# A change to a kernel

A Trainium2 kernel in raw Bass. Each change is traced through the code before it is run; then its result is given, and at the end why.

## The inputs

From the reference program:

~~~python
D_MODEL = 1024
BATCH = 1
SEQ = 256
DEPTH = 1
N_META = 16
D_MIX = 2 * D_MODEL
EPS = 1e-6
HG_WIDTH = D_MIX // 2
HG_DK = 128
HG_HEADS = HG_WIDTH // 128
HG_DV = HG_WIDTH // HG_HEADS
HG_KEY = HG_HEADS * HG_DK
HG_CHUNK = 16
M2_WIDTH = D_MIX - HG_WIDTH
M2_HEADDIM = 64
M2_HEADS = M2_WIDTH // M2_HEADDIM
M2_STATE = 128
M2_GROUPS = 2
M2_HPG = M2_HEADS // M2_GROUPS
M2_GN = M2_GROUPS * M2_STATE
M2_XBC = M2_WIDTH + 2 * M2_GN
M2_CONV = 4
M2_CHUNK = 64
DT_MIN = 1e-3
DT_MAX = 1e-1
D_FF = 2816
FFN_CONV = 3
PROJ_SIZES = (HG_KEY, HG_KEY, HG_WIDTH, HG_WIDTH, M2_WIDTH, M2_XBC, M2_HEADS)
D_PROJ = sum(PROJ_SIZES)
PROJ_SPLITS = tuple(int(v) for v in np.cumsum(PROJ_SIZES)[:-1])
HEAD_DIM = 64
N_ATT_HEADS = 6
N_KV_GROUPS = 2
ATT_WIDTH = N_ATT_HEADS * HEAD_DIM
KV_WIDTH = N_KV_GROUPS * HEAD_DIM
N_IDX_HEADS = 8
IDX_DIM = 32
TOPK_MAX = 256
Q_BLOCK = 128
CONV_CHANNELS = 384
SHORT_CONV_K = 3
N_CROSS_HEADS = 4
CROSS_WIDTH = N_CROSS_HEADS * HEAD_DIM
MEM_LEN = 256
def setup_inputs(seed=0):
    out = dict(first_inputs(seed))
    for name, value in second_inputs(seed + 1).items():
        if name != "x":
            out[name + "_2"] = value
    return out
def setup_inputs(seed=0):
    import zlib
    import numpy as np
    out = dict(_drawn_inputs(seed))
    spreads = {}
    factors = {'hg_lb_logits': 6.203,
     'ffn_conv_b': 2.864,
     'b_gate_2': 8.0,
     'g_mem_2': 8.0,
     'g_ffn_2': 4.085,
     'g_final_2': 2.729}
    for name, (base, spread) in spreads.items():
        noise = np.random.default_rng([zlib.crc32(name.encode()), seed]).standard_normal(out[name].shape)
        drawn = base * np.exp(spread * noise) if base else spread * noise
        out[name] = jnp.asarray(drawn.astype(out[name].dtype))
    for name, factor in factors.items():
        out[name] = (out[name] * factor).astype(out[name].dtype)
    return out
~~~

## The kernel

This version passes the check below. Parts that the changes do not touch are left out, as marked.

~~~python
from contextlib import ExitStack
from dataclasses import dataclass
import numpy as np
P = 128
D = 1024
KD = D // P
META, SEQ = 16, 256
T1 = META + SEQ
T2 = SEQ
SKIP = META - 2
T1F = T1 - SKIP
FF = 2816
MF = FF // P
HEADS = 8
CHUNK = 16
NCH = T1 // CHUNK
WIN = 2 * CHUNK
M2H = 16
EPS = 1e-6
TOPK = 64
IDX_HEADS = 8
ROT_A, ROT_I = 8, 4
THETA = 500000.0
FILL = -3.0e38
TAKEN = -3.4e38
PENALTY = -1.0e30
NB = T2 // P
C_Q, C_F, C_I, C_G, C_Z, C_X, C_B, C_C, C_DT = 0, 1024, 2048, 3072, 4096, 5120, 6144, 6400, 6656
C2_Q, C2_K, C2_V, C2_QI, C2_KI, C2_WI, C2_BG, C2_CG, C2_U, C2_QC, C2_GATE = (
    0, 384, 512, 640, 896, 928, 936, 1320, 1704, 2088, 2344)
VEC_PARTS = [("norm1", 8), ("hg_norm", 8), ("m2_conv", 48), ("m2_conv_b", 12), ("m2_norm", 8), ("m2_d", 8),
             ("norm2", 8), ("final1", 8), ("f1_conv", 132), ("f1_conv_b", 44), ("lb", 16), ("b_gate", 24),
             ("short", 9), ("g_mix", 8), ("g_mem", 8), ("g_ffn", 8), ("f2_conv", 132), ("g_final", 8)]
VEC, NVEC = {}, 0
# ... lines 35 to 37 left out
CON_PARTS = [("ident", P), ("ones", T1), ("reset", 2 * T1), ("eps", 1),
             ("rot_a", P), ("rot_i", P), ("cos_a", T2), ("sin_a", T2), ("cos_i", T2), ("sin_i", T2)]
CON, NCON = {}, 0
# ... lines 41 to 44 left out
NRAW, NSPLIT, SLAB = 4, 3, 2048
NSQ = 3
STAT = 7
BLOCKS = [(0, T1, P), (T1, T1 - P, P), (2 * T1 - P, T1 - 2 * P, T1 - 2 * P)]
# ... lines 49 to 84 left out
def columns(w, c, n, k0=0, nk=KD):
    return w[k0 * P:(k0 + nk) * P, c:c + n].rearrange("(k p) n -> p k n", p=P)
def make_slabs(A):
    slabs = []
    def add(w, col, tiles, x, tokens, nk=KD, wk0=0, first=True, last=True):
        width = sum(m for _, _, m in tiles)
        c0, parts = 0, []
        for kind, arg, m in tiles:
            parts.append((kind, arg, c0, m))
            c0 += m
        slabs.append(Slab(len(slabs), nk, width, [(0, width, columns(w, col, width, wk0, nk), 0, P)],
                          x, tokens, parts, first, last))
    def pieces(tiles, x="g"):
        c0, ps, parts = 0, [], []
        for kind, arg, m, cols in tiles:
            for off, w, col in cols:
                ps.append((c0 + off, w, columns(A["w_in_2"], col, w), 0, P))
            parts.append((kind, arg, c0, m))
            c0 += m
        slabs.append(Slab(len(slabs), KD, c0, ps, x, T2, parts))
    add(A["w_in"], C_DT, [("dt", 0, M2H)], "n1", T1)
    for p in range(4):
        for kind, col in (("f", C_F), ("q", C_Q), ("v", C_I), ("g", C_G)):
# ... lines 108 to 110 left out
    for kind, q in (("z", 0), ("z", 1), ("x", 0), ("x", 1), ("a", 0), ("z", 2), ("x", 2), ("a", 1), ("z", 3),
                    ("x", 3), ("a", 2), ("a", 3)):
# ... lines 113 to 125 left out
            def q_tile(r):
                return "q2", r, P, [(0, 64, C2_Q + 64 * r), (64, 64, C2_Q + 64 * (3 + r))]
# ... lines 128 to 154 left out
        for q in range(4):
            for k0, nk in ((0, 8), (8, 8), (16, 6)):
                add(A[down], 256 * q, [("down%d" % tag, 2 * q + i, P) for i in range(2)], "act%d.%d" % (tag, k0), T2,
                    nk=nk, wk0=k0, first=k0 == 0, last=k0 == 16)
    return slabs
def low_engine(n, half):
    return "vector" if n < 35 else "pool"
def plan(slabs):
    order, made = [], set()
    def put(*stage):
        order.append(stage)
        made.add(stage)
    background, held_back = [], []
    def later(stage, ticks=4):
        held_back.append([ticks, stage])
    def flush():
        while held_back:
            put(*held_back.pop(0)[1])
    def advance():
        for g in list(background):
            if next(g, "end") == "end":
                background.remove(g)
    def tick(steps):
        for h in list(held_back):
            h[0] -= 1
            if h[0] <= 0:
                held_back.remove(h)
                put(*h[1])
        for _ in range(steps):
            advance()
    def finish(*gens):
        for g in gens:
            while g in background:
                tick(1)
    primed, ran, turn = [0, 0], [0], [0]
    main_banks = [0, 1, 2]
    open_banks, on_bank, bank_of = {}, {}, {}
# ... lines 192 to 236 left out
    def norm_tile(name, k, parts=True, ticks=3):
        if parts:
            put("part", name, k)
        put("square", name, k)
        if k == (3 if name in ("s0", "s1") else KD - 1):
            later(("sum", name), ticks)
    def norm_finish(name):
        if ("sum", name) not in made:
            flush()
        put("fin", name)
    def after_xbc(m):
        for step in ("taps", "tanh", "out"):
            yield
            put("xbc_" + step, m)
        pads.remove(m)
    def after_z(m):
        yield
        put("z_silu", m)
    def after_ffn(tag, kind, m):
        yield
        put("f_taps", tag, kind, m)
        yield
        if kind == "gate":
            put("f_silu", tag, m)
            return
        put("f_mul", tag, m)
        yield
        put("f_high", tag, m)
        yield
        put("f_low", tag, m)
    pads, ropes = [], {}
    def read(n, i, kind, arg):
        if kind == "xbc":
            while len(pads) == 2:
                advance()
            pads.append(arg)
        if kind in ("q2", "qi", "k", "ki") and len(ropes) >= 4 and ropes[len(ropes) - 4] not in made:
            flush()
        put("read", n, i)
        made.add((kind, arg))
        if kind == "xbc":
            background.append(after_xbc(arg))
        elif kind == "z":
            background.append(after_z(arg))
        elif kind == "ob":
            norm_tile("n2", arg)
        elif kind[:-1] in ("gate", "val"):
            background.append(after_ffn(int(kind[-1]), kind[:-1], arg))
        elif kind == "down1":
            norm_tile("f", arg, parts=False)
        elif kind == "down2":
            norm_tile("o", arg, parts=False)
        elif kind == "wo":
            norm_tile("h", arg)
        elif kind in ("q2", "qi", "k", "ki"):
            ropes[len(ropes)] = ("rotate", kind, arg)
            later(("rotate", kind, arg), 7)
        elif kind == "wi":
            later(("turn_wi",))
        elif kind == "v2":
            later(("turn_v",), 7)
        elif kind == "vm" and arg == 1:
            later(("turn_vm",), 10)
# ... lines 300 to 319 left out
    def q_silu(p):
        yield
        put("q_tanh", p)
        yield
        put("q_silu", p)
# ... lines 325 to 366 left out
    def hg_pair(p):
        for j in range(2):
            yield from hg_head(2 * p + j)
    def hg_parts():
        while ("head_norm", HEADS - 1) not in made:
            yield
        for h in range(HEADS):
            put("mixA", h)
            yield
# ... lines 376 to 395 left out
    def m2_scores():
        while ("head_norm", HEADS - 1) not in made:
            yield
        for g in range(2):
            while ("xbc_out", 8 + g) not in made or ("xbc_out", 10 + g) not in made:
                yield
            for _ in range(2):
                yield
            put("cb", g)
            yield
    def m2_heads():
        def ready(h):
            m = h // 2
            return ("xbc_out", m) in made and ("cb", m // 4) in made and ("z_silu", m) in made
# ... lines 410 to 456 left out
    def mem_norm():
        for k in range(KD):
            norm_tile("m", k, ticks=12)
            for _ in range(5):
                yield
        while ("sum", "m") not in made:
            yield
        norm_finish("m")
    def between():
        norm_finish("f")
        put("final1", 0)
        for k in range(KD):
            if k + 1 < KD:
                put("final1", k + 1)
            norm_tile("g", k, ticks=50)
            yield
# ... lines 473 to 490 left out
    def attend(*units):
        active, waiting, since = [], list(units), 4
        while active or waiting:
            if waiting and since >= 4:
                active.append(waiting.pop(0))
                since = 0
            for u in list(active):
                if next(u, "end") == "end":
                    active.remove(u)
            since += 1
            yield
# ... lines 502 to 553 left out
    for kind, q in (("x", 0), ("x", 1), ("a", 0), ("z", 2), ("x", 2), ("a", 1), ("z", 3), ("x", 3), ("a", 2), ("a", 3)):
        while kind in "zx" and q >= 2 and ("m_gate", 2 * q - 3) not in made:
# ... lines 556 to 596 left out
        kind, at = stage[0], stage[1:]
# ... lines 598 to 648 left out
    def __init__(self, engine):
        self.e, self.passed = engine, {}
    def wait_ge(self, sem, value):
        if value > self.passed.get(sem.name, 0):
            self.e.wait_ge(sem, value)
            self.passed[sem.name] = value
def build_program(nc, A, out):
    from concourse import mybir
    F, R, I32 = mybir.dt.float32, mybir.dt.float32r, mybir.dt.int32
    ALU, ACT, AX = mybir.AluOpType, mybir.ActivationFunctionType, mybir.AxisListType
    MUL, ADD, SUB, MAX, MIN = ALU.mult, ALU.add, ALU.subtract, ALU.max, ALU.min
    ctx = ExitStack()
    with ctx:
        top = [(nc.sbuf_base + 63) // 64 * 64]
        LIMIT = nc.sbuf_top - 64
        def place(name, shape, dt, cursor):
            t = nc.alloc_sbuf_tensor_at(name, list(shape), dt, offset=cursor[0])
            cursor[0] += (int(np.prod(shape[1:])) * 4 + 63) // 64 * 64
            assert cursor[0] <= LIMIT, (name, cursor[0], LIMIT)
            return t
        def keep(name, shape, dt=F):
            return place(name, shape, dt, top)
# ... lines 671 to 677 left out
        H = keep("H", [P, KD, T1])
        XH, XL = keep("XH", [P, KD, T1], R), keep("XL", [P, KD, T1], R)
        SQ = keep("SQ", [P, NSQ, T1])
        ACC = keep("ACC", [P, T1])
# ... lines 682 to 684 left out
        conv_half = keep("conv_half", [P, 60])
        phase = top[0]
        def con_(name, w, rows=P):
            return con[0:rows, CON[name]:CON[name] + w]
        def vcol(name, i):
            return vec[:, VEC[name] + i:VEC[name] + i + 1]
# ... lines 691 to 694 left out
        banks = [ctx.enter_context(nc.psum_tensor(f"bank{i}", [P, 512], F)) for i in range(8)]
        cur = [phase]
# ... lines 697 to 701 left out
        kinv, kend, v_ = (place(n, [P, 2 * WP], F, cur) for n in ("hg_kinv", "hg_kend", "hg_v"))
# ... lines 703 to 708 left out
        score = [place(f"hg_score{i}", [P, T1], F, cur) for i in range(2)]
        state = place("hg_state", [P, NCH // 2, P], F, cur)
        hg_end = cur[0]
        cur = [after_outputs]
        MAH, MAL = place("MAH", [P, 8, T1], R, cur), place("MAL", [P, 8, T1], R, cur)
        MBH, MBL = place("MBH", [P, 8, T1], R, cur), place("MBL", [P, 8, T1], R, cur)
        Z_ = place("m2_Z", [P, 4, T1], F, cur)
        cur = [max(cur[0], hg_end)]
        zth = place("m2_zth", [P, T1], F, cur)
        mpad = place("m2_pad", [P, 2, T1 + 3], F, cur)
        mcv = place("m2_cv", [P, 2, T1], F, cur)
        mth = place("m2_th", [P, 2, T1], F, cur)
        BC = place("m2_BC", [P, 4, T1], F, cur)
        CBW = T1 + 144 + 16
        CBT = place("m2_CBT", [P, 2, CBW], F, cur)
        dtT = place("m2_dtT", [P, 3 * M2H], F, cur)
        nacT = place("m2_nacT", [P, 3 * M2H], F, cur)
        DT = [place(f"m2_dt{i}", [M2H, T1], F, cur) for i in range(4)]
        ac_mid = place("m2_ac_mid", [M2H, T1], R, cur)
        ac_parts, pick = place("m2_ac_parts", [80, T1], R, cur), place("m2_pick", [80, M2H], R, cur)
        over = [phase]
        SEG = [place(f"m2_SEG{i}", [P, CBW], F, c) for i, c in enumerate((over, cur))]
        MT = [place(f"m2_MT{i}", [P, CBW], F, c) for i, c in enumerate((over, cur))]
        XTOK = place("m2_XTOK", [P, 3 * P], F, over)
        X_ = place("m2_X", [P, 4, T1], F, over)
        Y_ = place("m2_Y", [P, 4, T1], F, over)
        rg = place("m2_rg", [P, T1], F, over)
        assert over[0] <= after_outputs
        cur = [phase]
        AH, AL = place("AH", [P, MF, T2], R, cur), place("AL", [P, MF, T2], R, cur)
        fcv = place("ff_cv", [P, 4, T2], F, cur)
        MEMR = place("MEMR", [P, KD, T2], F, cur)
        MEMH, MEML = place("MEMH", [P, KD, T2], R, cur), place("MEML", [P, KD, T2], R, cur)
        mem_rstd = place("mem_rstd", [P, T2], F, cur)
        MACC = place("mem_acc", [P, T2], F, cur)
        MSQ = place("mem_sq", [P, T2], F, cur)
        cur = [phase]
# ... lines 746 to 764 left out
        PT = place("PT", [P, 2, 4 * P], F, cur)
        CG = place("CG", [P, 3, T2], F, cur)
# ... lines 767 to 770 left out
        YAH, YAL = place("YAH", [P, 3, T2], R, cur), place("YAL", [P, 3, T2], R, cur)
        YCH, YCL = place("YCH", [P, 3, T2], R, cur), place("YCL", [P, 3, T2], R, cur)
        YMH, YML = place("YMH", [P, 2, T2], R, cur), place("YML", [P, 2, T2], R, cur)
        G2 = place("G2", [P, 24, T2], F, cur)
        cur = [phase]
        MG = place("MG", [P, KD, T2], F, cur)
        MGH, MGL = place("MGH", [P, KD, T2], R, cur), place("MGL", [P, KD, T2], R, cur)
        assert cur[0] <= temps_end
        def con2_(name, w):
            return con2[:, CON[name] - NCON1:CON[name] - NCON1 + w]
        slabs = make_slabs(A)
        order, bank_of = plan(slabs)
# ... lines 783 to 788 left out
        S = {name: ctx.enter_context(nc.semaphore(name)) for name in total}
        L = {name: ctx.enter_context(nc.semaphore("landed_" + name))
             for name in ("vec", "h0", "h1", "con", "mask", "heads", "mem", "con2", "out", *("raw%d" % i for i in range(NRAW)))}
        S["lb_v"], S["lb_a"], S["zeros"] = (ctx.enter_context(nc.semaphore(n)) for n in ("lb_v", "lb_a", "zeros"))
        def at(name, *stage, back=0):
            return S[name], value[(name, *stage)] - back
        tile_of = {t[:2]: (s.n, i) for s in slabs for i, t in enumerate(s.tiles) if s.last}
# ... lines 796 to 800 left out
        xbc_turn = {a: i for i, (_, a) in enumerate([t[:2] for s in slabs for t in s.tiles if t[0] == "xbc"])}
        xbc_nth = {i: a for a, i in xbc_turn.items()}
# ... lines 803 to 808 left out
        def evicted(kind, arg):
            return at("evict", "read", *tile_of[kind, arg])
        def lowered(n, half):
            return at("low_" + low_engine(n, half), "low", n, half)
        def tile_done(n, i):
            return at("tile", "mm", n, i, slabs[n].nk - 1)
        def view(t, s):
            return t[:, 0:s.nk * s.width].rearrange("p (k n) -> p k n", k=s.nk)
        def half_of(s, half):
            middle, end = (s.nk + 1) // 2 * s.width, s.nk * s.width
            return slice(0, middle) if half == 0 else slice(middle, end)
        OPERANDS = {"n1": (XH, XL, 0), "mixA": (MAH, MAL, SKIP), "mixB": (MBH, MBL, SKIP), "n2": (XH, XL, 0),
# ... lines 821 to 840 left out
        NORMS = {"n1": (T1, "norm1", ACC, D, rstd, STAT, None), "s0": (T1, None, ACC, 4 * P, rg, STAT, "n1"),
# ... lines 842 to 845 left out
        def norm_source(name, k):
            if name == "n1":
                return H[:, k, :]
            if name == "n2":
                return H[:, k, SKIP:]
            if name == "m":
                return MEMR[:, k, :]
            if name[0] == "s":
                return Y_[:, k, :]
            return H2[k]
        def norm_ready(name, k):
            if name == "n1":
                return L["h%d" % (k // 4)], 16
            if name == "m":
                return L["mem"], 16
            if name == "g":
                return at("final1", "final1", k)
            if name[0] == "s":
                return at("m_mul", "m_gate", 4 * int(name[1]) + k)
            return evicted({"n2": "ob", "f": "down1", "h": "wo", "o": "down2"}[name], k)
        def norm_last(name):
            return 3 if name[0] == "s" else KD - 1
        def adder(name):
            return "add_g" if name == "g" else "add_m" if name == "m" else "add_v"
        IN_BANKS = {"n2": (4, 5), "f": (4, STAT), "h": (4, STAT), "o": (4, STAT), "m": (5, 6)}
        def square_to(name, k):
            T, acc = NORMS[name][0], NORMS[name][2]
            if k == 0:
                return acc[:, 0:T]
            if name in IN_BANKS and k < KD - 1:
                return banks[IN_BANKS[name][k % 2]][:, 0:T]
            return MSQ[:, 0:T] if name == "m" else SQ[:, k % NSQ, 0:T]
        def square_free(name, k):
            ring = 2 if name in IN_BANKS else NSQ
            if k - ring >= 1 and not (name in IN_BANKS and k == KD - 1):
                return at(adder(name), "square", name, k - ring)
            before = NORMS[name][6]
            return at("sum", "sum", before) if before else None
        def hg_half(t, j):
            return t[:, j * T1:(j + 1) * T1]
        def chunks(t):
            return t.rearrange("p (c s) -> p c s", s=CHUNK)
        def padded(t):
            return t.rearrange("p (c s) -> p c s", s=WIN)[:, :, 0:CHUNK]
        def head_parts(h):
            p, j = divmod(h, 2)
            return p, j, kend[:, j * WP:(j + 1) * WP], v_[:, j * WP:(j + 1) * WP], qdec[p % 2][:, j * T1:(j + 1) * T1]
        def seg_halves(t):
            return t[:, 0:416], t[0:16, 416:432]
        def conv_at(kind, m):
            g, col = int(kind[-1]), m + (MF if kind[:-1] == "val" else 0)
            return g, col, "f%d_conv" % g
        def conv_shift(g, k):
            if g == 1:
                return slice(0, T2), slice(T1F - T2 - 2 + k, T1F - 2 + k)
            return slice(2 - k, T2), slice(0, T2 - 2 + k)
        def ffn_bank(g, what, m):
            return banks[bank_of[tile_of["%s%d" % (what, g), m]]]
        def bank_free(n, i):
            kind, arg = slabs[n].tiles[i][:2]
            if kind[:-1] == "gate":
                return at("f_av", "f_mul", int(kind[-1]), arg)
            if kind[:-1] == "val":
                return at("f_l", "f_low", int(kind[-1]), arg)
            if kind in ("mg1", "mg2"):
                return at("mg_v" if kind == "mg1" else "mg_l", "read", n, i)
            return at("evict", "read", n, i)
        def rope_to(kind, arg):
            return kiT[:] if kind == "ki" else kT[:] if kind == "k" else (qiT if kind == "qi" else qT)[:, arg, :]
        def unit_parts(kind, r, e, n):
            half = slice(64 * e, 64 * e + 64)
            if kind == "s":
                return half, qT[half, r, n * P:(n + 1) * P], kT[half, 0:(n + 1) * P], (n + 1) * P
            return half, qcT[half, r, n * P:(n + 1) * P], kmT[half, r, :], T2
        MUL_HALF = 0.5
# ... lines 921 to 943 left out
        def tensor_program(engine):
            pe = Engine(engine)
            def mm(o, lhsT, rhs, start, stop):
                return engine.matmul(o, lhsT, rhs, start=start, stop=stop, skip_group_check=True)
            stat_free = None
            for stage in order:
# ... lines 950 to 1066 left out
                elif kind == "head_sum":
                    pe.wait_ge(*at("head_a", "head_end", a[0]))
                    mm(banks[STAT][:, 0:T1], ones[:, 0:P], SQ[:, a[0] % NSQ, 0:T1], True, True).then_inc(S["head_sum"])
                elif kind == "cb":
                    g = a[0]
                    pe.wait_ge(*at("xout", "xbc_out", 8 + g))
                    pe.wait_ge(*at("xout", "xbc_out", 10 + g))
                    if g == 0:
                        pe.wait_ge(*at("mean_a", "head_mean", HEADS - 1, back=1))
                    else:
                        pe.wait_ge(*at("cb_v", "cb", 0))
                    for jt, (c0, w, rows) in enumerate(BLOCKS):
                        ins = mm(banks[STAT][0:rows, c0:c0 + w], BC[:, g, jt * P:jt * P + rows], BC[:, 2 + g, jt * P:jt * P + w],
                                 jt == 0, True)
                    ins.then_inc(S["cb_p"])
                elif kind == "m_spread":
                    h = a[0]
                    pe.wait_ge(*at("dt_v", "dt", 6))
                    if h:
                        pe.wait_ge(*at("m_seg", "m_seg", h - 1))
                    else:
                        pe.wait_ge(*at("head_v", "head_out", HEADS - 1, 3))
                    pe.wait_ge(*at("dt_a", "dt", 8))
                    pe.wait_ge(*at("dt_v", "dt", 8))
                    mm(banks[4][:, 0:T1], pick[:, h:h + 1].to_broadcast([80, P]), ac_parts[:], True, True
                       ).then_inc(S["m_spread"])
                elif kind == "m_xturn":
                    m = a[0]
                    pe.wait_ge(*at("xout", "xbc_out", m))
                    if m:
                        pe.wait_ge(*at("m_xcopy", "m_xcopy", m - 1))
# ... lines 1098 to 1100 left out
                elif kind == "m_out":
                    h = a[0]
                    e, M = h % 2, MT[h % 2]
                    pe.wait_ge(*at("m_decay", "m_decay", h))
                    pe.wait_ge(*at("m_xcopy", "m_xcopy", h // 2))
                    if h >= 2:
                        pe.wait_ge(*at("m_gate", "m_gate", h // 2 - 1))
                    for jt, (c0, w, rows) in enumerate(BLOCKS):
                        ins = mm(banks[5][64 * e:64 * e + 64, jt * P:T1], XTOK[0:rows, jt * P + 64 * e:jt * P + 64 * e + 64],
# ... lines 1110 to 1194 left out
        def scalar_program(engine):
            act = Engine(engine)
            def fn(o, i, func, scale=1.0, bias=0.0):
                return engine.activation(o, i, func, bias=bias, scale=scale)
# ... lines 1199 to 1204 left out
            for stage in order:
# ... lines 1206 to 1230 left out
                elif kind == "fin":
                    T, _, _, n, factor, b, _ = NORMS[a[0]]
                    act.wait_ge(*at("sum", "sum", a[0]))
                    act.wait_ge(L["con"], 16)
                    fn(lnv[:, 0:T], banks[b][:, 0:T], ACT.Ln, scale=1.0 / n, bias=eps).then_inc(S["fin"])
                    act.wait_ge(*at("fin", "fin", a[0], back=1))
                    if a[0] == "s1":
# ... lines 1238 to 1240 left out
                        act.wait_ge(*at("evict", "read", last_of[x], len(slabs[last_of[x]].tiles) - 1))
                    elif a[0] == "g":
                        act.wait_ge(*at("final1", "final1", KD - 1))
                    fn(factor[:, 0:T], lnv[:, 0:T], ACT.Exp, scale=-0.5).then_inc(S["fin"])
                elif kind == "read":
                    n, i = a
                    what, arg = slabs[n].tiles[i][:2]
                    if what == "xbc":
                        j = xbc_turn[arg] % 2
                        act.wait_ge(*at("evict", *stage))
                        act.wait_ge(S["lb_v"], 8)
                        if xbc_turn[arg] >= 2:
                            act.wait_ge(*at("xout", "xbc_out", xbc_nth[xbc_turn[arg] - 2]))
                        fn(mcv[:, j, :], mpad[:, j, 3:3 + T1], ACT.Identity, scale=conv_half[:, 36 + arg:37 + arg],
                           bias=conv_half[:, 48 + arg:49 + arg]).then_inc(S["xcv"])
                    elif what[:-1] in ("gate", "val"):
                        g, col, conv = conv_at(what, arg)
                        u = ffn_turn[what, arg]
                        act.wait_ge(*at("evict", *stage))
                        if u >= 4:
# ... lines 1261 to 1263 left out
                        if g == 1:
                            fn(o, i_, ACT.Identity, scale=w, bias=vcol("f1_conv_b", col)).then_inc(S["f_cv"])
                        else:
                            fn(o, i_, ACT.Copy, scale=w).then_inc(S["f_cv"])
                    elif what == "u":
                        act.wait_ge(*at("u_v", *stage, back=2))
                        fn(ccv[:, arg, :], cpad[:, 2:], ACT.Copy, scale=vcol("short", 6 + arg)).then_inc(S["u_a"])
                    elif what == "bg":
                        act.wait_ge(*at("bg_v", *stage))
# ... lines 1273 to 1350 left out
                elif kind == "head_root":
                    h = a[0]
                    r, before = SQ[:, h % NSQ, :], SQ[:, (h - 1) % NSQ, :]
                    act.wait_ge(*at("mean_a", "head_mean", h))
                    fn(before, before, ACT.Exp, scale=-0.5).then_inc(S["mean_a"])
                    fn(r, r, ACT.Exp, scale=-0.5).then_inc(S["mean_a"])
                elif kind == "mixA":
                    h = a[0]
                    act.wait_ge(*at("norm_v", "head_norm", HEADS - 1))
                    act.wait_ge(*at("head_p", "head_out", HEADS - 1, 6))
                    fn(MAH[:, h, :], O_all[:, h, :], ACT.Copy).then_inc(S["mix_ah"])
                elif kind == "xbc_tanh":
                    j = xbc_turn[a[0]] % 2
                    act.wait_ge(*at("xtap", "xbc_taps", a[0]))
                    fn(mth[:, j, :], mcv[:, j, :], ACT.Tanh).then_inc(S["xth"])
                elif kind == "z_silu":
                    m = a[0]
                    act.wait_ge(*evicted("z", m))
                    if m:
                        act.wait_ge(*at("zout", "z_silu", m - 1))
                    fn(zth[:], Z_[:, m % 4, :], ACT.Tanh).then_inc(S["zth"])
                elif kind == "dt" and a[0] == 0:
                    x, e, s_, d = DT
                    act.wait_ge(*at("dt_v", *stage))
                    fn(e[:], x[:], ACT.Abs).then_inc(S["dt_a"])
                    act.wait_ge(*at("dt_a", *stage, back=1))
                    fn(e[:], e[:], ACT.Exp, scale=-1.0).then_inc(S["dt_a"])
                elif kind == "dt" and a[0] == 4:
                    act.wait_ge(L["heads"], 16)
                    fn(heads16[:, 2:3], heads16[:, 1:2], ACT.Exp).then_inc(S["dt_a"])
                elif kind == "dt" and a[0] == 7:
                    act.wait_ge(*at("dt_v", "dt", 4))
                    act.wait_ge(S["zeros"], 9)
                    act.wait_ge(L["con"], 16)
                    fn(ac_parts[0:M2H, :], DT[1][:], ACT.Copy).then_inc(S["dt_a"])
                    for r in (0, 32, 64):
                        fn(pick[r:r + M2H, :], con[r:r + M2H, CON["ident"] + r:CON["ident"] + r + M2H], ACT.Copy
                           ).then_inc(S["dt_a"])
                    act.wait_ge(*at("dt_v", *stage))
                    fn(ac_mid[:], DT[2][:], ACT.Copy).then_inc(S["dt_a"])
                elif kind == "dt" and a[0] == 8:
                    act.wait_ge(*at("dt_a", "dt", 7))
                    fn(ac_parts[32:32 + M2H, :], ac_mid[:].bitcast(F), ACT.Copy).then_inc(S["dt_a"])
                elif kind == "m_xcopy":
                    m = a[0]
# ... lines 1396 to 1400 left out
                elif kind == "m_exp":
                    h = a[0]
                    act.wait_ge(*at("m_seg", "m_seg", h))
                    for part in seg_halves(SEG[h % 2]):
                        fn(part, part, ACT.Exp).then_inc(S["m_exp"])
# ... lines 1406 to 1457 left out
        def vector_program(engine):
            v = Engine(engine)
            def tt(o, x, y, op):
                return engine.tensor_tensor(o, x, y, op)
            def ts(o, x, s1, op0, s2=None, op1=None):
                return engine.tensor_scalar(o, x, s1, None, op0) if op1 is None else engine.tensor_scalar(o, x, s1, s2, op0, op1)
            def stt(o, x, s1, y, op0, op1):
                return engine.scalar_tensor_tensor(out=o, in0=x, scalar=s1, in1=y, op0=op0, op1=op1)
# ... lines 1466 to 1481 left out
            for stage in order:
# ... lines 1483 to 1582 left out
                elif kind == "head_out" and a[1] < 4:
                    h, T = a
                    for c in range(2):
# ... lines 1586 to 1591 left out
                            engine.tensor_copy(state[:, 0, :], u).then_inc(S["head_v"])
                        else:
# ... lines 1594 to 1596 left out
                            stt(state[:, n, :], state[:, n - 1, :], small[:, 16 + 8 * (h % 2) + n:17 + 8 * (h % 2) + n], u,
                                MUL, ADD).then_inc(S["head_v"])
                elif kind == "head_norm":
                    n = a[0]
                    v.wait_ge(*at("mean_a", "head_root", n | 1, back=1 - n % 2))
                    v.wait_ge(*at("head_a", "head_end", n, back=1))
                    stt(O_all[:, n, :], O_all[:, n, :], vcol("hg_norm", n), SQ[:, n % NSQ, :], MUL, MUL).then_inc(S["norm_v"])
                    v.wait_ge(*at("norm_v", *stage, back=1))
                    v.wait_ge(*at("gout", "g_silu", n))
# ... lines 1606 to 1610 left out
                elif kind == "xbc_taps":
                    m = a[0]
                    j = xbc_turn[m] % 2
                    v.wait_ge(*at("xcv", "read", *tile_of["xbc", m]))
                    for k in range(3):
                        if k:
                            v.wait_ge(*at("xtap", *stage, back=3 - k))
                        stt(mcv[:, j, :], mpad[:, j, k:k + T1], conv_half[:, 12 * k + m:12 * k + m + 1], mcv[:, j, :], MUL, ADD
                            ).then_inc(S["xtap"])
                elif kind == "xbc_out":
                    m = a[0]
                    j = xbc_turn[m] % 2
                    v.wait_ge(*at("xth", "xbc_tanh", m))
                    if 4 <= m < 8:
                        v.wait_ge(*at("m_gate", "m_gate", m - 4))
                    dest = BC[:, m - 8, :] if m >= 8 else X_[:, m % 4, :]
                    stt(dest, mth[:, j, :], 1.0, mcv[:, j, :], ADD, MUL).then_inc(S["xout"])
                elif kind == "z_silu":
                    Z = Z_[:, a[0] % 4, :]
                    v.wait_ge(*at("zth", *stage))
                    stt(Z, zth[:], 1.0, Z, ADD, MUL).then_inc(S["zout"])
                elif kind == "dt":
                    dt_step(v, a[0], tt, ts, stt)
                elif kind == "cb":
                    g = a[0]
                    v.wait_ge(*at("cb_p", *stage))
                    for to, part in zip(seg_halves(CBT[:, g, :]), seg_halves(banks[STAT])):
                        engine.tensor_copy(to, part).then_inc(S["cb_v"])
                elif kind == "m_seg":
                    h = a[0]
                    v.wait_ge(*at("m_spread", "m_spread", h))
                    v.wait_ge(*at("dt_v", "dt", 6))
                    if h >= 2:
                        v.wait_ge(*at("m_decay", "m_decay", h - 2))
                    for jt, (c0, w, rows) in enumerate(BLOCKS):
                        ts(SEG[h % 2][0:rows, c0:c0 + w], banks[4][0:rows, jt * P:T1],
                           nacT[0:rows, 16 * jt + h:16 * jt + h + 1], ADD, 0.0, MIN).then_inc(S["m_seg"])
                elif kind == "m_decay":
                    h = a[0]
                    g, M = h // 8, MT[h % 2]
                    v.wait_ge(*at("m_exp", "m_exp", h))
                    v.wait_ge(*at("cb_g", "cb", g))
                    if h >= 2:
                        v.wait_ge(*at("m_out", "m_out", h - 2))
                    for jt, (c0, w, rows) in enumerate(BLOCKS):
                        stt(M[0:rows, c0:c0 + w], SEG[h % 2][0:rows, c0:c0 + w], dtT[0:rows, 16 * jt + h:16 * jt + h + 1],
                            CBT[0:rows, g, c0:c0 + w], MUL, MUL).then_inc(S["m_decay"])
                elif kind == "m_gate":
                    m = a[0]
                    v.wait_ge(*at("m_out", "m_out", 2 * m + 1))
                    if m >= 4:
                        v.wait_ge(*at("mix_bl", "mixB", m - 4))
                    stt(Y_[:, m % 4, :], X_[:, m % 4, :], vcol("m2_d", m), banks[5][:, 0:T1], MUL, ADD).then_inc(S["m_gate"])
                elif kind == "mixB":
                    k = a[0]
                    Y = Y_[:, k % 4, :]
# ... lines 1667 to 1768 left out
        def dt_step(v, step, tt, ts, stt):
            engine = v.e
            x, e, s_, d = DT
            if step == 0:
                v.wait_ge(*evicted("dt", 0))
                v.wait_ge(L["heads"], 16)
                ts(x[:], x[:], heads16[:, 0:1], ADD).then_inc(S["dt_v"])
            elif step == 1:
                v.wait_ge(*at("dt_a", "dt", 0))
                ts(s_[:], e[:], 2.0, ADD).then_inc(S["dt_v"])
                v.wait_ge(*at("dt_v", "dt", 1, back=2))
                engine.reciprocal(s_[:], s_[:]).then_inc(S["dt_v"])
                v.wait_ge(*at("dt_v", "dt", 1, back=1))
                tt(s_[:], s_[:], e[:], MUL).then_inc(S["dt_v"])
            elif step == 2:
                v.wait_ge(*at("dt_v", "dt", 1))
                tt(e[:], s_[:], s_[:], MUL).then_inc(S["dt_v"])
            elif step == 3:
                terms = 9
                v.wait_ge(*at("dt_v", "dt", 2))
                ts(d[:], e[:], 2.0 / (2 * terms + 1), MUL).then_inc(S["dt_v"])
                for n in range(terms - 1, 0, -1):
                    v.wait_ge(*at("dt_v", "dt", 3, back=n))
                    stt(d[:], d[:], 2.0 / (2 * n + 1), e[:], ADD, MUL).then_inc(S["dt_v"])
            elif step == 4:
                v.wait_ge(*at("dt_v", "dt", 3))
                stt(d[:], d[:], 2.0, s_[:], ADD, MUL).then_inc(S["dt_v"])
                v.wait_ge(*at("dt_v", "dt", 4, back=4))
                stt(d[:], x[:], 0.0, d[:], MAX, ADD).then_inc(S["dt_v"])
                v.wait_ge(*at("dt_a", "dt", 4))
                ts(heads16[:, 3:4], heads16[:, 2:3], -1.0, MUL).then_inc(S["dt_v"])
                v.wait_ge(*at("dt_v", "dt", 4, back=2))
                ts(x[:], d[:], heads16[:, 3:4], MUL).then_inc(S["dt_v"])
                v.wait_ge(*at("dt_v", "dt", 4, back=1))
                v.wait_ge(L["con"], 16)
                engine.tensor_tensor_scan(e[:], con_("ones", T1, M2H), x[:], 0.0, MUL, ADD).then_inc(S["dt_v"])
            elif step == 6:
                v.wait_ge(*at("dt_p", "dt", 5))
                for c0, rows in ((0, P), (32, 16)):
                    w = 32 if c0 == 0 else 16
                    ts(dtT[0:rows, c0:c0 + w], banks[STAT][0:rows, c0:c0 + w], 1.0, MUL).then_inc(S["dt_v"])
                    ts(nacT[0:rows, c0:c0 + w], banks[STAT][0:rows, 48 + c0:48 + c0 + w], -1.0, MUL).then_inc(S["dt_v"])
            elif step == 7:
                v.wait_ge(*at("dt_a", "dt", 7, back=4))
                tt(s_[:], e[:], ac_parts[0:M2H, :].bitcast(F), SUB).then_inc(S["dt_v"])
            elif step == 8:
                v.wait_ge(*at("dt_a", "dt", 7))
                v.wait_ge(S["zeros"], 9)
                tt(ac_parts[64:64 + M2H, :], s_[:], ac_mid[:].bitcast(F), SUB).then_inc(S["dt_v"])
        def read(v, stage, tt, ts, stt):
            n, i = stage[1:]
            s = slabs[n]
            kind, arg = s.tiles[i][:2]
            m, T = s.tiles[i][3], s.tokens
# ... lines 1823 to 1828 left out
            if kind == "dt":
                tt(DT[0][:], bank, factor, MUL).then_inc(S["evict"])
            elif kind == "f":
                p, j = divmod(arg, 2)
                if p:
                    v.wait_ge(*at("gate_x", "gates", p - 1, 6, back=1))
                tt(hg_half(f_, j), bank, factor, MUL).then_inc(S["evict"])
            elif kind == "q":
                p, j = divmod(arg, 2)
                if p:
                    v.wait_ge(*at("gate_v", "gates", p - 1, 5, back=1))
                stt(hg_half(q_, j), bank, 0.5, factor, MUL, MUL).then_inc(S["evict"])
            elif kind == "v":
                v.wait_ge(S["zeros"], 3)
                if arg >= 2:
                    v.wait_ge(*at("head_p", "head_scores", arg - 2))
                tt(padded(v_[:, arg % 2 * WP:(arg % 2 + 1) * WP]), chunks(bank), chunks(factor), MUL).then_inc(S["evict"])
            elif kind == "g":
                stt(G_all[:, arg, :], bank, 0.5, factor, MUL, MUL).then_inc(S["evict"])
            elif kind == "xbc":
                j = xbc_turn[arg] % 2
                v.wait_ge(S["zeros"], 7)
                if xbc_turn[arg] >= 2:
                    v.wait_ge(*at("xout", "xbc_out", xbc_nth[xbc_turn[arg] - 2]))
                tt(mpad[:, j, 3:3 + T1], bank, factor, MUL).then_inc(S["evict"])
            elif kind == "z":
                if arg >= 4:
                    v.wait_ge(*at("m_mul", "m_gate", arg - 4))
                stt(Z_[:, arg % 4, :], bank, 0.5, factor, MUL, MUL).then_inc(S["evict"])
            elif kind in ("oa", "ob"):
                if kind == "ob":
                    v.wait_ge(*evicted("oa", arg))
                tt(H[:, arg, SKIP:], bank, H[:, arg, SKIP:], ADD).then_inc(S["evict"])
            elif kind[:-1] in ("gate", "val"):
                tt(bank, bank, factor, MUL).then_inc(S["evict"])
            elif kind in ("down1", "down2", "wo"):
                tt(H2[arg], bank, H2[arg], ADD).then_inc(S["evict"])
            elif kind == "km":
                tt(kmT[:, arg, :], bank, factor, MUL).then_inc(S["evict"])
            elif kind == "vm":
                tt(vT[:, arg, :], bank, factor, MUL).then_inc(S["evict"])
            elif kind in ("qi", "ki", "q2", "k"):
                rope_read(v, kind, arg, bank, factor, tt)
            elif kind == "wi":
                tt(wi[:], bank, factor, MUL).then_inc(S["evict"])
            elif kind == "v2":
                v.wait_ge(*at("vt_a", "turn_vm"))
                tt(vT[:, 0, :], bank, factor, MUL).then_inc(S["evict"])
            elif kind == "cg":
                tt(CG[:, arg, :], bank, factor, MUL).then_inc(S["evict"])
# ... lines 1879 to 1906 left out
            elif kind in ("mg1", "mg2"):
# ... lines 1908 to 1912 left out
                    v.wait_ge(*at("evict", "read", *tile_of["mg0", arg]))
                    tt(MG[:, arg, :], bank, MG[:, arg, :], ADD).then_inc(S["mg_v"])
                else:
                    v.wait_ge(*at("mg_v", "read", *tile_of["mg1", arg]))
                    tt(bank, bank, MG[:, arg, :], ADD).then_inc(S["mg_v"])
                    v.wait_ge(*at("mg_h", *stage))
                    stt(MGL[:, arg, 0:T2], bank, MUL_HALF, MGH[:, arg, 0:T2].bitcast(F), MUL, SUB).then_inc(S["mg_l"])
        def rope_read(v, kind, arg, bank, factor, tt):
            turn = rope_turn[kind, arg]
            if turn >= 4:
                v.wait_ge(*at("rot_v", "rotate", *rope_nth[turn - 4]))
            tt(rraw[:, turn % 4, :], bank, factor, MUL).then_inc(S["evict"])
        def gpsimd_program(engine):
            pool = Engine(engine)
            for stage in order:
                kind, a = stage[0], stage[1:]
                if kind == "square" and a[0] == "n1":
                    k = a[1]
                    pool.wait_ge(*norm_ready("n1", k))
                    if k >= 1 + NSQ:
                        pool.wait_ge(*square_free("n1", k))
                    engine.tensor_tensor(square_to("n1", k), H[:, k, :], H[:, k, :], MUL).then_inc(S["square_g"])
                elif kind == "split" and a == (2, 0):
                    for t in (kinv[:], kend[:], v_[:], score[0][:], score[1][:], mpad[:, 0, 0:3], mpad[:, 1, 0:3],
                                  ac_parts[:].bitcast(F), pick[:].bitcast(F)):
                        engine.memset(t, 0.0).then_inc(S["zeros"])
                elif kind == "low" and low_engine(*a) == "pool":
                    n, half = a
                    c = half_of(slabs[n], half)
                    pool.wait_ge(*at("high", "split", n, half))
                    engine.tensor_tensor(w_low[n % NSPLIT][:, c], raw[n % NRAW][:, c], w_high[n % NSPLIT][:, c].bitcast(F), SUB
                                         ).then_inc(S["low_pool"])
                elif kind == "square" and a[0] == "g":
                    k = a[1]
                    if 0 < k < KD - 1:
                        pool.wait_ge(*at("square_a", *stage))
                        if k > 1:
                            pool.wait_ge(*at("add_g", "square", "g", k - 1))
                        engine.tensor_tensor(ACC[:, 0:T2], ACC[:, 0:T2], square_to("g", k), ADD).then_inc(S["add_g"])
                elif kind == "cb":
                    g = a[0]
                    pool.wait_ge(*at("cb_v", *stage))
                    for c0, w, rows in BLOCKS:
                        dg = CBT[0:rows, g, c0:c0 + rows]
# ... lines 1957 to 1962 left out
                    engine.tensor_tensor(Y_[:, m % 4, :], Y_[:, m % 4, :], Z_[:, m % 4, :], MUL).then_inc(S["m_mul"])
# ... lines 1964 to 1982 left out
def kernel(**inputs):
# ... lines 1984 to 1987 left out
    def rows(x):
        return np.reshape(x, (-1, P)).T
# ... lines 1990 to 2006 left out
    for n, v in laid.items():
        v = np.ascontiguousarray(v)
        arrays[f"in_{n}"] = v
        aps[n] = nc.dram_tensor(f"in_{n}", v.shape, mybir.dt.from_np(v.dtype), kind="ExternalInput").ap()
    out = nc.dram_tensor("out_T", (D, T2), mybir.dt.float32, kind="ExternalOutput").ap()
# ... lines 2012 to 2015 left out
~~~

## The check

Each version is built for the chip and then run in the instruction-level simulator with its race detector on. The run must end, and the outputs must be finite and agree with the reference within bounds. A version can fail by a data race, a semaphore race, a deadlock, NaN or inf, wrong values, a read of memory that it has not written, or a refusal by the build. The simulator fills memory that was never written with NaN and refuses most reads of bytes that still belong to an earlier tile.

## Change 1, to the kernel above

~~~diff
--- before.py
+++ after.py
@@ -158,7 +158,7 @@
                     nk=nk, wk0=k0, first=k0 == 0, last=k0 == 16)
     return slabs
 def low_engine(n, half):
-    return "vector" if n < 35 else "pool"
+    return "vector" if n < 19 else "pool"
 def plan(slabs):
     order, made = [], set()
     def put(*stage):
@@ -715,7 +715,6 @@
         Z_ = place("m2_Z", [P, 4, T1], F, cur)
         cur = [max(cur[0], hg_end)]
         zth = place("m2_zth", [P, T1], F, cur)
-        mpad = place("m2_pad", [P, 2, T1 + 3], F, cur)
         mcv = place("m2_cv", [P, 2, T1], F, cur)
         mth = place("m2_th", [P, 2, T1], F, cur)
         BC = place("m2_BC", [P, 4, T1], F, cur)
@@ -727,7 +726,7 @@
         ac_mid = place("m2_ac_mid", [M2H, T1], R, cur)
         ac_parts, pick = place("m2_ac_parts", [80, T1], R, cur), place("m2_pick", [80, M2H], R, cur)
         over = [phase]
-        SEG = [place(f"m2_SEG{i}", [P, CBW], F, c) for i, c in enumerate((over, cur))]
+        SEG = [banks[4], banks[6]]
         MT = [place(f"m2_MT{i}", [P, CBW], F, c) for i, c in enumerate((over, cur))]
         XTOK = place("m2_XTOK", [P, 3 * P], F, over)
         X_ = place("m2_X", [P, 4, T1], F, over)
@@ -907,6 +906,10 @@
                 return at("f_av", "f_mul", int(kind[-1]), arg)
             if kind[:-1] == "val":
                 return at("f_l", "f_low", int(kind[-1]), arg)
+            if kind == "xbc":
+                return at("xtap", "xbc_taps", arg)
+            if kind == "z":
+                return at("zout", "z_silu", arg)
             if kind in ("mg1", "mg2"):
                 return at("mg_v" if kind == "mg1" else "mg_l", "read", n, i)
             return at("evict", "read", n, i)
@@ -1082,13 +1085,15 @@
                 elif kind == "m_spread":
                     h = a[0]
                     pe.wait_ge(*at("dt_v", "dt", 6))
-                    if h:
-                        pe.wait_ge(*at("m_seg", "m_seg", h - 1))
+                    if h >= 2:
+                        pe.wait_ge(*at("m_decay", "m_decay", h - 2))
+                    elif h:
+                        pe.wait_ge(*at("head_v", "head_mask", HEADS - 1, back=3))
                     else:
                         pe.wait_ge(*at("head_v", "head_out", HEADS - 1, 3))
                     pe.wait_ge(*at("dt_a", "dt", 8))
                     pe.wait_ge(*at("dt_v", "dt", 8))
-                    mm(banks[4][:, 0:T1], pick[:, h:h + 1].to_broadcast([80, P]), ac_parts[:], True, True
+                    mm(SEG[h % 2][:, 0:T1], pick[:, h:h + 1].to_broadcast([80, P]), ac_parts[:], True, True
                        ).then_inc(S["m_spread"])
                 elif kind == "m_xturn":
                     m = a[0]
@@ -1251,7 +1256,7 @@
                         act.wait_ge(S["lb_v"], 8)
                         if xbc_turn[arg] >= 2:
                             act.wait_ge(*at("xout", "xbc_out", xbc_nth[xbc_turn[arg] - 2]))
-                        fn(mcv[:, j, :], mpad[:, j, 3:3 + T1], ACT.Identity, scale=conv_half[:, 36 + arg:37 + arg],
+                        fn(mcv[:, j, :], banks[bank_of[n, i]][:, 0:T1], ACT.Identity, scale=conv_half[:, 36 + arg:37 + arg],
                            bias=conv_half[:, 48 + arg:49 + arg]).then_inc(S["xcv"])
                     elif what[:-1] in ("gate", "val"):
                         g, col, conv = conv_at(what, arg)
@@ -1368,7 +1373,7 @@
                     act.wait_ge(*evicted("z", m))
                     if m:
                         act.wait_ge(*at("zout", "z_silu", m - 1))
-                    fn(zth[:], Z_[:, m % 4, :], ACT.Tanh).then_inc(S["zth"])
+                    fn(zth[:], banks[bank_of[tile_of["z", m]]][:, 0:T1], ACT.Tanh).then_inc(S["zth"])
                 elif kind == "dt" and a[0] == 0:
                     x, e, s_, d = DT
                     act.wait_ge(*at("dt_v", *stage))
@@ -1380,7 +1385,7 @@
                     fn(heads16[:, 2:3], heads16[:, 1:2], ACT.Exp).then_inc(S["dt_a"])
                 elif kind == "dt" and a[0] == 7:
                     act.wait_ge(*at("dt_v", "dt", 4))
-                    act.wait_ge(S["zeros"], 9)
+                    act.wait_ge(S["zeros"], 7)
                     act.wait_ge(L["con"], 16)
                     fn(ac_parts[0:M2H, :], DT[1][:], ACT.Copy).then_inc(S["dt_a"])
                     for r in (0, 32, 64):
@@ -1615,8 +1620,9 @@
                     for k in range(3):
                         if k:
                             v.wait_ge(*at("xtap", *stage, back=3 - k))
-                        stt(mcv[:, j, :], mpad[:, j, k:k + T1], conv_half[:, 12 * k + m:12 * k + m + 1], mcv[:, j, :], MUL, ADD
-                            ).then_inc(S["xtap"])
+                        to, of = slice(3 - k, T1), slice(0, T1 - 3 + k)
+                        stt(mcv[:, j, to], banks[bank_of[tile_of["xbc", m]]][:, of], conv_half[:, 12 * k + m:12 * k + m + 1],
+                            mcv[:, j, to], MUL, ADD).then_inc(S["xtap"])
                 elif kind == "xbc_out":
                     m = a[0]
                     j = xbc_turn[m] % 2
@@ -1626,9 +1632,11 @@
                     dest = BC[:, m - 8, :] if m >= 8 else X_[:, m % 4, :]
                     stt(dest, mth[:, j, :], 1.0, mcv[:, j, :], ADD, MUL).then_inc(S["xout"])
                 elif kind == "z_silu":
-                    Z = Z_[:, a[0] % 4, :]
                     v.wait_ge(*at("zth", *stage))
-                    stt(Z, zth[:], 1.0, Z, ADD, MUL).then_inc(S["zout"])
+                    if a[0] >= 4:
+                        v.wait_ge(*at("m_mul", "m_gate", a[0] - 4))
+                    stt(Z_[:, a[0] % 4, :], zth[:], 1.0, banks[bank_of[tile_of["z", a[0]]]][:, 0:T1], ADD, MUL
+                        ).then_inc(S["zout"])
                 elif kind == "dt":
                     dt_step(v, a[0], tt, ts, stt)
                 elif kind == "cb":
@@ -1640,10 +1648,8 @@
                     h = a[0]
                     v.wait_ge(*at("m_spread", "m_spread", h))
                     v.wait_ge(*at("dt_v", "dt", 6))
-                    if h >= 2:
-                        v.wait_ge(*at("m_decay", "m_decay", h - 2))
-                    for jt, (c0, w, rows) in enumerate(BLOCKS):
-                        ts(SEG[h % 2][0:rows, c0:c0 + w], banks[4][0:rows, jt * P:T1],
+                    for jt, (c0, w, rows) in reversed(list(enumerate(BLOCKS))):
+                        ts(SEG[h % 2][0:rows, c0:c0 + w], SEG[h % 2][0:rows, jt * P:T1],
                            nacT[0:rows, 16 * jt + h:16 * jt + h + 1], ADD, 0.0, MIN).then_inc(S["m_seg"])
                 elif kind == "m_decay":
                     h = a[0]
@@ -1813,7 +1819,7 @@
                 tt(s_[:], e[:], ac_parts[0:M2H, :].bitcast(F), SUB).then_inc(S["dt_v"])
             elif step == 8:
                 v.wait_ge(*at("dt_a", "dt", 7))
-                v.wait_ge(S["zeros"], 9)
+                v.wait_ge(S["zeros"], 7)
                 tt(ac_parts[64:64 + M2H, :], s_[:], ac_mid[:].bitcast(F), SUB).then_inc(S["dt_v"])
         def read(v, stage, tt, ts, stt):
             n, i = stage[1:]
@@ -1846,15 +1852,9 @@
             elif kind == "g":
                 stt(G_all[:, arg, :], bank, 0.5, factor, MUL, MUL).then_inc(S["evict"])
             elif kind == "xbc":
-                j = xbc_turn[arg] % 2
-                v.wait_ge(S["zeros"], 7)
-                if xbc_turn[arg] >= 2:
-                    v.wait_ge(*at("xout", "xbc_out", xbc_nth[xbc_turn[arg] - 2]))
-                tt(mpad[:, j, 3:3 + T1], bank, factor, MUL).then_inc(S["evict"])
+                tt(bank, bank, factor, MUL).then_inc(S["evict"])
             elif kind == "z":
-                if arg >= 4:
-                    v.wait_ge(*at("m_mul", "m_gate", arg - 4))
-                stt(Z_[:, arg % 4, :], bank, 0.5, factor, MUL, MUL).then_inc(S["evict"])
+                stt(bank, bank, 0.5, factor, MUL, MUL).then_inc(S["evict"])
             elif kind in ("oa", "ob"):
                 if kind == "ob":
                     v.wait_ge(*evicted("oa", arg))
@@ -1933,7 +1933,7 @@
                         pool.wait_ge(*square_free("n1", k))
                     engine.tensor_tensor(square_to("n1", k), H[:, k, :], H[:, k, :], MUL).then_inc(S["square_g"])
                 elif kind == "split" and a == (2, 0):
-                    for t in (kinv[:], kend[:], v_[:], score[0][:], score[1][:], mpad[:, 0, 0:3], mpad[:, 1, 0:3],
+                    for t in (kinv[:], kend[:], v_[:], score[0][:], score[1][:],
                                   ac_parts[:].bitcast(F), pick[:].bitcast(F)):
                         engine.memset(t, 0.0).then_inc(S["zeros"])
                 elif kind == "low" and low_engine(*a) == "pool":
~~~

### Trace

1. Hunks in diff order.
   - `low_engine`: slabs 19..34 move their low split from Vector to GpSimd (`low_vector`/`low_pool`).
   - `mpad` is removed. `SEG` becomes `[banks[4], banks[6]]`.
   - The buffers after these in `cur` and `over` shift down.
   - `bank_free`: xbc waits `xtap`, z waits `zout`.
   - `m_spread` writes `SEG[h % 2]` with new waits.
   - The ScalarE xbc Identity and z Tanh read the main bank.
   - `zeros` waits go from 9 to 7, and the memset list loses two entries.
   - Taps and `z_silu` read the bank. `m_seg` works in place in reversed order. The xbc and z evictions write the bank in place.

2. Low split. Does moving slabs 19..34 lose a wait? The GpSimd branch has `pool.wait_ge(*at("high", "split", n, half))` and increments `low_pool`. `lowered` picks its semaphore through the same `low_engine`, so consumers follow. All operands are SBUF (`raw`, `w_high`, `w_low`), which GpSimd may access. The ring guard for `w_low` is not visible in either branch. The `high` wait is the printed guard, and the Vector form and `signals` are left out.

3. `zeros`. The list was kinv, kend, v_, score0, score1, two pads, ac_parts, pick: 9. It is now 7, with ac_parts sixth and pick seventh. `dt` 7 and `dt` 8 both wait 7, so both fills are complete. The `v` eviction waits 3, still kinv, kend, v_. The old xbc wait for 7 guarded only the pads, which no longer exist.

4. Taps. Old tap k read `mpad[k+t]`, which is x[t+k-3], with zeros for negative indices.
   - k=0: `to` is 3..271, `of` is 0..268, both 269 wide.
   - k=1: `to` is 2..271, `of` is 0..269, 270 wide.
   - k=2: `to` is 1..271, `of` is 0..270, 271 wide.
   - The unshifted tap is the ScalarE Identity, which writes all 272 columns of `mcv` first.
   
   The sums are the same. Each stage still gives three `xtap` increments, so `back=3 - k` holds.

5. Order on the xbc bank. Vector evicts in place, ScalarE waits `evict`, the first tap waits `xcv`, and the bank is freed at the full `xtap`. ScalarE's read precedes `xcv`, which precedes the taps, so the next matmul is behind both readers. `mcv[j]` reuse still has ScalarE's wait on `xbc_out` of turn-2. Each instruction has one PSUM tensor input (`mcv` and `factor` are the SBUF sides, if `factor` is SBUF as before), all fp32.

6. Order on the z bank. The eviction stores 0.5·bank·factor in the bank. ScalarE waits `evicted("z", m)`, and Tanh goes to `zth` after `zout` of m-1. Vector waits `zth` and writes `Z_`, and the bank is free at `zout`. The guard on overwriting `Z_` moved along: `if a[0] >= 4` wait `m_mul` of m-4. Vector's read of the evicted bank follows its own eviction through ScalarE's chain, so the read-after-write has a semaphore.

7. Can the longer hold deadlock? `after_z` puts `z_silu` on its second advance, and `after_xbc` puts taps on its second. Gate banks are already held until `f_mul`. For z 4 and 5, `z_silu` needs `m_gate` 0 and 1. The plan holds slab z q=2 until `("m_gate", 1)` is made, and q=3 until `m_gate` 3, so those waits point backward. Bank picking in `plan` and `run` is left out. With several ticks inside a slab, the release falls before reuse by all that is printed.

8. `m_seg` in place. BLOCKS = (0,272,128), (272,144,128), (416,16,16).
   - jt=2 reads rows 0:16, columns 256:272, writes 416:432.
   - jt=1 reads 128:272, writes 272:416.
   - jt=0 reads and writes 0:272.
   
   Does an earlier write destroy a later source? Block 2 writes beyond 416, block 1 writes from 272, and the raw row at 0:272 is intact until block 0, element onto itself. A later block overwriting what an earlier one read is covered by the Trainium skill's PSUM page: VectorE queues are strict FIFO, and its VectorE page says the next op waits for the pipe to empty. Width 432 fits 512 columns.

9. Written bytes. `m_spread` fills 0:272 on 128 partitions. `m_seg` fills 272:416 on 128 and 416:432 on 16. `seg_halves` reads exactly `[:, 0:416]` and `[0:16, 416:432]`. `m_decay` reads the three blocks: one PSUM input, with `CBT` and `dtT` in SBUF. Nothing unwritten is read.

10. Ring of two banks. h=0 uses bank 4, h=1 bank 6, h=2 bank 4, h=15 bank 6. `m_spread` 2 waits `m_decay` 0, all three increments; `m_decay` waits `m_exp`, which waits `m_seg`. So TensorE, Vector and ScalarE never meet in one bank. The removed `m_seg` wait on `m_decay` h-2 now travels through `m_spread`. `m_spread` overwrites with start set.

11. First use of bank 6. h=1 waits `head_mask` of head 7, `back=3`, on `head_v`. h=0 already waited `head_v` at `head_out` 7,3, on the same counter and covering the last head's printed Vector output. Does `m_xturn` or a held main bank use bank 6 then? Its bank is in the left-out lines. The printed ones give `main_banks` 0..2, bank 5 to `m_out`, bank 7 to STAT. No printed line shows a clash. Later, `n2` squares use banks 4 and 5 and `m` squares use 5 and 6, which come after the gated heads by plan as far as shown.

12. Shifted SBUF. `over` loses CBW·4 = 432·4 = 1728 bytes. Old: X_ at 4992, Y_ at 9344. New: MT0 at 0, XTOK 1728, X_ 3264, Y_ 7616, rg 11968..13056. The bound `over[0] <= after_outputs` loosens. The region lies below the outputs' end, so presumably over `O_all` and `G_all`, 8·272·4 = 8704 bytes each. If `O_all` is first, X_ slot 0 now covers head 3 instead of heads 4 and 5, and slot 3 covers head 6. `mixA` reads heads in ascending order, so every `X_` alias moves to data consumed earlier. MT0 takes the place of SEG0, but is written later, in `m_decay`. The placement line itself is left out.

13. The `cur` side. `mcv`, `mth`, `BC`, `CBT` and the rest start from `max(cur[0], hg_end)` plus `zth`, so moving down by the pads keeps them above the hg buffers. SEG1 is gone, and space only shrinks. `Z_` keeps its address, and its first write moves later on the same engine.

14. Weighing. No certain fault was found. Arithmetic, increment counts, initialisation and bank handover all close in the printed lines. The riskiest new access is `m_spread` for odd h into bank 6. It closes for reuse by the `m_decay` h-2 wait and for first use by `head_v`; the residual doubt is the unseen bank of `m_xturn`, then the longer hold of main banks. The forecast is a pass.

Verdict before the run: it passes the check (chance of passing: 77 in 100).

### Result

The version failed with a data race.

~~~text
RaceCondition: Single-core race (core 0)
WRITE(bank4) without proper synchronization with prior op READ(bank4) which is DVE instruction #342, but this WRITE is only synchronized with DVE instructions through #339.
Prior Instruction I-11300 : DVE TensorScalarPtr wait:S[dt_v]>=23 out=[dt.float32@bank4_set+416:[[512, 16], [1, 16]]] in=[dt.float32@bank4_set+256:[[512, 16], [1, 16]], dt.float32@m2_nacT_105_set+32:[[48, 16], [1, 1]], 0] op0=AluOpType.add reverse0=False op1=AluOpType.min reverse1=False apply_transpose=False is_tensor_scalar_addr=False is_scalar_tensor_tensor=False is_tensor_tensor_scan=False negate_second_output=False  update:S[m_seg]++1
Current Instruction I-11302 : DVE TensorScalarPtr out=[dt.float32@bank4_set:[[512, 128], [1, 272]]] in=[dt.float32@bank4_set:[[512, 128], [1, 272]], dt.float32@m2_nacT_105_set:[[48, 128], [1, 1]], 0] op0=AluOpType.add reverse0=False op1=AluOpType.min reverse1=False apply_transpose=False is_tensor_scalar_addr=False is_scalar_tensor_tensor=False is_tensor_tensor_scan=False negate_second_output=False  update:S[m_seg]++1
~~~

## Trying a fix

The message reports a same-engine write-after-read on bank 4. Prior DVE instruction #342, I-11300, is block 2 of `m_seg` for h=0: it reads columns 256:272 on 16 partitions and writes from 416. Current I-11302 is block 0, which writes 0:272, but is synchronized only through #339. Block 1 between them reads 128:272, so it is exposed too. The line giving `ts` `SEG[h % 2]` as source and destination set this off; formerly the source was bank 4 and the destination SBUF. Reversing the blocks fixes the issue order but supplies no completion wait. Block 0 must wait for two `m_seg` increments of its stage, which is `back=1` from three. Block 1 writes only 272:416, clear of block 2, and needs none. The taps already wait between updates.

~~~diff
--- before.py
+++ after.py
@@ -1650,4 +1650,6 @@
                     v.wait_ge(*at("dt_v", "dt", 6))
                     for jt, (c0, w, rows) in reversed(list(enumerate(BLOCKS))):
+                        if jt == 0:
+                            v.wait_ge(*at("m_seg", *stage, back=1))
                         ts(SEG[h % 2][0:rows, c0:c0 + w], SEG[h % 2][0:rows, jt * P:T1],
                            nacT[0:rows, 16 * jt + h:16 * jt + h + 1], ADD, 0.0, MIN).then_inc(S["m_seg"])
~~~

The wait covers block 2 and block 1 before block 0 overwrites their source, for both banks and every head. It asks only for increments already issued by Vector, so it adds no cycle and changes no count. The remaining risk is a fault that this one hid: the first use of bank 6 at h=1, the left-out bank of `m_xturn`, or a later reuse of bank 4 or 6. The printed waits close the head ring, so a pass is likely. Chance of passing: 85 in 100.

The patched version passed the check.

The run confirms that the added wait cures the fault: both earlier block reads finish before `jt == 0` overwrites their columns. It also bears out bank 6 in the simulator, though nothing was run on a chip. The patch keeps every part of the change and gives up only the overlap of block 0 with blocks 1 and 2. No other printed place shows the same slip. No hunk of the change was tested alone.

## Why change 1 failed

A Vector write over bytes that an earlier Vector instruction reads needs a wait or an explicit drain under this checker, even on one queue; the message shows that the queue alone is not enough. Before the change a separate SBUF `SEG` kept every write off the sources.

Harm on a chip is unclear, since the check ran only in the simulator. The Trainium skill makes the Vector queue strict FIFO and measures a stale same-engine read after write; the fault here is a write after a read.

The trace in hindsight. Step 8 asked the right question and closed it wrongly. It saw that a later block overwrites what an earlier one read, then relied on "VectorE queues are strict FIFO" and "the next op waits for the pipe to empty". The VectorE page that it cites qualifies the second: the gap is not a data-visibility fence, and an instruction that is not held starts earlier. All three blocks read and write from quadrant 0 of PSUM, and their `nacT` scalars start in quadrant 0 of SBUF, so that page's model gives no hold between them.

Printed code pointed the same way. In the first kernel `m_decay` reads `SEG[h % 2]` on Vector, and `m_seg` two heads later waits `*at("m_decay", "m_decay", h - 2)` before it writes that buffer, a wait between Vector instructions for a write after a read. Step 8 counted order of values and took it for synchronisation.

Step 14 carried the error into "No certain fault was found", and ranked `m_spread` for odd h into bank 6 as the riskiest access. The patched version keeps that bank choice and those waits, and the check found nothing there.

To carry over. When a blocked operation is turned in place, intersect each block's write range with every earlier block's read range. Each overlap needs a wait or an explicit drain under this checker, even when both instructions are on VectorE and the order of values is right. The wait may be direct, as in the patch, or reach the write through a chain, as `m_decay` of head h - 2 reaches `m_seg` through `m_spread`.
